# A change to a kernel

A Trainium2 kernel in raw Bass. Each change is traced through the code before it is run; then its result is given, and at the end why.

## The inputs

From the reference program:

~~~python
D_MODEL = 1024
BATCH = 1
SEQ = 512
DEPTH = 2
D_MIX = D_MODEL
W_CONV = D_MIX // 4
W_GLA = D_MIX // 4
W_MLA = D_MIX // 4
W_CFM = D_MIX // 4
SC_WIDTH = 3
GLA_HEADS = 4
GLA_DV = W_GLA // GLA_HEADS
GLA_DK = GLA_DV // 2
GLA_LOWRANK = 16
GLA_TAU = 16.0
GLA_CHUNK = 64
MLA_HEADS = 4
MLA_V_DIM = W_MLA // MLA_HEADS
MLA_NOPE = 64
MLA_ROPE = 32
MLA_Q_RANK = 256
MLA_KV_RANK = 128
ROPE_BASE = 10000.0
Q_BLOCK = 128
CFM_WIDTH = 31
D_FF = 2816
FFN_CONV_WIDTH = 3
DN_ALPHA = (2.0 * DEPTH) ** 0.25
DN_BETA = (8.0 * DEPTH) ** -0.25
EPS = 1e-5
SPLIT_SIZES = (
    W_CONV, W_CONV, W_CONV,
    GLA_HEADS * GLA_DK, GLA_HEADS * GLA_DK, W_GLA, W_GLA,
    GLA_LOWRANK, GLA_LOWRANK,
    MLA_Q_RANK, MLA_KV_RANK, MLA_ROPE,
    2 * W_CFM,
)
D_IN = sum(SPLIT_SIZES)
DEPTH_2 = 1
CTX_LEN = 256
GRID_W = 64
MIX_W = 2 * D_MODEL
SSD_HEADDIM = 64
SSD_W = 3 * MIX_W // 4
SSD_HEADS = SSD_W // SSD_HEADDIM
SSD_GROUPS = 4
SSD_HPG = SSD_HEADS // SSD_GROUPS
SSD_STATE = 128
def setup_inputs(seed=0):
    out = dict(first_inputs(seed))
    for name, value in second_inputs(seed + 1).items():
        if name != "x":
            out[name + "_2"] = value
    return out
def setup_inputs(seed=0):
    import zlib
    import numpy as np
    out = dict(_drawn_inputs(seed))
    spreads = {}
    factors = {'b_gla_a': 8.0,
     'g_gla_head': 6.704,
     'g_mla_q': 6.305,
     'g_mla_kv': 4.272,
     'g_cfm_ln': 5.17,
     'b_cfm_ln': 4.92,
     'g_branch': 3.417,
     'ctx_2': 7.158,
     'c_ctx_2': 8.0,
     'b_mod_2': 2.88,
     'norm1_w_2': 5.312,
     'norm2_w_2': 3.384,
     'conv_b_2': 21.996,
     'd_skip_2': 35.232,
     'ssd_norm_w_2': 6.205,
     'pool_scale_2': 2.799,
     'router_b_2': 6.975,
     'b1_2': 24.877,
     'b2_2': 64.0,
     'final_norm_w_2': 8.148}
    for name, (base, spread) in spreads.items():
        noise = np.random.default_rng([zlib.crc32(name.encode()), seed]).standard_normal(out[name].shape)
        drawn = base * np.exp(spread * noise) if base else spread * noise
        out[name] = jnp.asarray(drawn.astype(out[name].dtype))
    for name, factor in factors.items():
        out[name] = (out[name] * factor).astype(out[name].dtype)
    return out
~~~

## The kernel

This version passes the check below. Parts that the changes do not touch are left out, as marked.

~~~python
from contextlib import ExitStack
import numpy as np
import concourse.bass as bass
from concourse import mybir
P = 128
T = 512
TB = T // P
D = 1024
KD = D // P
DEPTH = 2
D_FF = 2816
KF = D_FF // P
HEADS = 4
# ... lines 14 to 18 left out
SUB = 16
# ... lines 20 to 35 left out
GW = HPG * HEAD_W
# ... lines 37 to 53 left out
TILE = 1024
# ... lines 55 to 72 left out
def offsets(spec, start=0):
    out, at = {}, start
# ... lines 75 to 84 left out
PROJ = ["a0", "a1", "gate0", "gate1", "misc", "ckv", "cq0", "cq1", "q", "k",
        "b0", "b1", "c0", "c1", "h0", "h1", "gg0", "gg1"]
SLOT = {n: i for i, n in enumerate(PROJ)}
class Count:
    def __init__(self, key, found, prefix=()):
        self.key, self.found, self.prefix, self.n = key, found, prefix, 0
    def note(self, *name):
        self.found[self.prefix + name] = (self.key, self.n)
# ... lines 93 to 101 left out
def build(nc, io, marks, found):
    with ExitStack() as ctx:
# ... lines 104 to 107 left out
        pe_done, act_done, dve_done = sem("pe_done"), sem("act_done"), sem("dve_done")
# ... lines 109 to 125 left out
        s_used = sem("weight_tile_used")
# ... lines 127 to 134 left out
        hT = sb("hT", [P, KD, T])
        x_at = -(-nc.sbuf_base // 32) * 32
        xT = sb("xT", [P, KD, T])
        sq = sb("sq", [P, KD, T])
# ... lines 139 to 153 left out
        def col(l, name, i=0):
            a = COMMON_AT[name][0] if l is None else at_ + l * LAYER_N + LAYER_AT[name][0]
            return cols[:, a + i:a + i + 1]
# ... lines 157 to 169 left out
        proj = rows(len(PROJ))
# ... lines 171 to 228 left out
        def squares(width):
            if width == T:
                return sq[:]
            return sq[:, 0:KD * width // T, :].rearrange("p k t -> p (k t)").rearrange("p (k t) -> p k t", t=width)
# ... lines 233 to 277 left out
        def when(*name):
            return marks[name][1] if marks is not None else 1
        def reached(*name):
            return (sems[marks[name][0]], marks[name][1]) if marks is not None else (pe_done, 1)
# ... lines 282 to 293 left out
        def _(sp):
            sp.dma_start(consts[:], io["consts"]).then_inc(s_in, 16)
            sp.dma_start(cols[:], io["cols"]).then_inc(s_in, 16)
            sp.dma_start(xT[:], io["x"].rearrange("p (k t) -> p k t", t=T)).then_inc(s_in, 16)
# ... lines 298 to 308 left out
            def load(e, t, signal, count):
                if t < 2 * KD:
                    src = io["w1"][bass.ds(e * KD + t % KD, 1)].rearrange("a p n -> p (a n)")
                    src = src[:, t // KD * TILE:(t // KD + 1) * TILE]
                else:
                    src = io["w2"][bass.ds(e * KD + t - 2 * KD, 1)].rearrange("a p n -> p (a n)")
                sp.wait_ge(signal, count)
                sp.dma_start(ring[:, t % RING, :], src).then_inc(s_tile[t % RING], 16)
# ... lines 317 to 337 left out
            sp.dma_start(io["out"].rearrange("p (k t) -> p k t", t=T), xT[:]).then_inc(s_out, 16)
            sp.wait_ge(s_out, 16)
        @block.gpsimd
        def _(pool):
# ... lines 342 to 349 left out
            for half in range(2):
                for at, name, n in ((0, "b1", 2 * D), (2 * D, "b2", D)):
                    pool.dma_start(biases_raw[half * 32:half * 32 + 32, at:at + n], io[name]).then_inc(s_bias, 16)
# ... lines 353 to 436 left out
        def _(pe):
            did = Count("pe", found)
            state = {"job": 0, "tile": 0, "pending": 0, "stream": 0, "mod": 0}
            holder = [None] * 8
            def bank(*name):
                b = state["job"] % 8
                state["job"] += 1
                if holder[b] is not None:
                    pe.wait_ge(*reached("free", *holder[b]))
                holder[b] = name
                found[("bank",) + name] = ("bank", b)
                return banks[b]
            def mm(out, l, r, start, stop, *full):
                ins = nc.tensor.matmul(out, l, r, start=start, stop=stop)
                if full:
                    ins.then_inc(pe_done, did.up(("full",) + full))
                elif state["pending"]:
                    ins.then_inc(s_used, state["pending"])
                    state["pending"] = 0
            def loaded(index):
                n = state["tile"]
                state["tile"] += 1
# ... lines 459 to 461 left out
            def tile():
                if state["stream"] == MOD_AT:
                    state["stream"] += 6 * KD
                state["stream"] += 1
                return loaded(state["stream"] - 1)
            def modulation(part):
                out = bank("mod", part)
                first, n = MOD_PARTS[part]
                assert state["mod"] == first
                pe.wait_ge(act_done, when("csil"))
                for m in range(n):
                    w = loaded(MOD_AT + first + m).rearrange("p (k m) -> p k m", m=P)
                    for k in range(KD):
                        mm(out[:, 2 * m:2 * m + 2], w[:, k, :], csil[:, 2 * k:2 * k + 2], k == 0, k == KD - 1,
                           *(("mod", part) if (m, k) == (n - 1, KD - 1) else ()))
                    used()
# ... lines 478 to 508 stand in the diff
                chunks(("kswap", l), lambda k: w[:, k, 32:128], lambda k: hT[:, k, :], KD, 96)
                used()
                for name in PROJ[5:10]:
                    project(("proj", l, name))
                w0 = tile().rearrange("p (k m) -> p k m", m=MIX)
                w1 = tile().rearrange("p (k m) -> p k m", m=MIX)
                for b in range(TB):
                    out = bank("gv", l, b)
                    for k in range(KD):
                        mm(out[:, 0:MIX], hT[:, k, b * P:(b + 1) * P], (w0 if k < 4 else w1)[:, k % 4, :],
                           k == 0, k == KD - 1, *(("gv", l, b) if k == KD - 1 else ()))
# ... lines 520 to 530 stand in the diff
                for b in range(TB):
                    mm(bank("mv", l, b)[:, 0:MIX], ckv[:, b * P:(b + 1) * P], wkv[:, MIX:2 * MIX], True, True,
                       "mv", l, b)
                pe.wait_ge(dve_done, when("normed", ("q", l), 1))
                for h in range(HEADS):
                    chunks(("qh", l, h), lambda k: wq[:, k, h * P:h * P + 96], lambda k: cq[:, k, :], 2, 96)
                    chunks(("qswap", l, h), lambda k: wq[:, k, h * P + 32:h * P + P], lambda k: cq[:, k, :], 2, 96)
                for d in range(2):
                    chunks(("la", l, d), lambda k: wkv[0:32, 2 * MIX + d * P:2 * MIX + (d + 1) * P],
                           lambda k: proj[0:32, SLOT["misc"], :], 1)
                used(2)
                def scores(i):
                    pe.wait_ge(dve_done, when("query", l, i // TB))
                    chunks(("score", l, i), lambda k: qc[0:96, i // TB, i % TB * P:(i % TB + 1) * P],
                           lambda k: kc[0:96, i // TB, :], 1)
                def values(name, vals, probs_of, h):
                    o = DV * (h % 2)
                    out = bank(*name)
                    for s in range(TB):
                        mm(out[o:o + DV, :], vals[:, s, h * DV:(h + 1) * DV], probs_of(s), s == 0, s == TB - 1,
# ... lines 551 to 555 left out
                for i in range(HEADS * TB):
# ... lines 557 to 559 left out
                    out = bank("turn", l, i)
# ... lines 561 to 567 left out
                for j in range(TB):
                    modulation(("gla", l, j))
                    for d in range(2):
                        pe.wait_ge(dve_done, when("kdec", l, j, d))
                        out = bank("gdiag", l, j, d)
                        for i in range(NSUB):
                            mm(out[:, i * 64:(i + 1) * 64], kdec[:, d, i, :], qdiag[:, d, j, i * 64:(i + 1) * 64],
# ... lines 575 to 578 left out
                    for h in range(HEADS):
                        out = bank("goff", l, j, h)
                        hp = slice(DK * h, DK * (h + 1))
                        if j > 0:
                            mm(out[:, 0:j * P], khat[hp, 1, j % 2, :], qhat[hp, 1, j % 2, 0:j * P], True, True,
                               *(("goff", l, j, h) if j == TB - 1 else ()))
# ... lines 585 to 590 stand in the diff
                for c in range(2):
                    norm(("gla", l, c), sq, c, 1, const("heads64"), center=False)
                modulation(("cfm", l))
                norm(("cfm", l), proj, 0, 2, ones_mix)
                for b in range(4):
                    norm(("branch", l, b), sq, 2 * b, 2, ones_mix, center=False)
                for b in range(4):
                    pe.wait_ge(dve_done, when("normed", ("branch", l, b), 1))
                for m in range(KD):
# ... lines 600 to 609 stand in the diff
                    for k in range(KF):
                        if k % 8 == 0:
                            w = tile().rearrange("p (k m) -> p k m", m=P)
                        if m == 0:
                            pe.wait_ge(dve_done, when("act_ff", l, k))
                        mm(out[:], w[:, k % 8, :], act_ff[:, k, :], k == 0, k == KF - 1,
# ... lines 616 to 621 stand in the diff
            norm(("x1",), None, 0, KD, ones_d, center=False)
            for k in range(KD):
                pe.wait_ge(act_done, when("norm_out", ("ctx1",), k))
                pe.wait_ge(act_done, when("norm_out", ("x1",), k))
            def turn(c):
                for kind, n, src in (("x", TB, conv_x[:, c % 2] if c < XC else b_t[:, c - XC]),
                                     ("c", CB, conv_c[:, c % 2])):
                    pe.wait_ge(act_done, when("conv_out", kind, c))
                    out = bank("tok", kind, c)
                    for b in range(n):
                        ins = nc.tensor.transpose(out[:, b * P:(b + 1) * P], src[:, b * P:(b + 1) * P], ident)
                    ins.then_inc(pe_done, did.up(("full", "tok", kind, c)))
            w = tile().rearrange("p (k m) -> p k m", m=P)
            out = bank("dt")
            for b in range(NB):
                src, o = (xT, b * P) if b < TB else (hc, (b - TB) * P)
                for k in range(KD):
                    mm(out[:, b * DT_W:(b + 1) * DT_W], src[:, k, o:o + P], w[:, k, 0:DT_W], k == 0, k == KD - 1,
                       *(("dt",) if (b, k) == (NB - 1, KD - 1) else ()))
            used()
            for c in range(XC + 2 * GROUPS):
                w = tile().rearrange("p (k m) -> p k m", m=P)
                chunks(("chan", "x", c), lambda k: w[:, k, :], lambda k: xT[:, k, :], KD)
                if c < XC + GROUPS:
                    chunks(("chan", "c", c), lambda k: w[:, k, :], lambda k: hc[:, k, :], KD, width=CTX)
# ... lines 647 to 658 left out
            for s, (d, kind, b) in enumerate(SCAN):
                if kind == "x":
# ... lines 661 to 678 left out
                    for g in range(GROUPS):
                        if g == 0:
                            pe.wait_ge(dve_done, when("state", SCAN_PREV[s]))
# ... lines 682 to 689 left out
                for g in range(GROUPS):
                    src = (btok if kind == "x" else bctx)[:, b, g * P:(g + 1) * P]
# ... lines 692 to 700 left out
            for g in range(4):
                w = tile().rearrange("p (k m) -> p k m", m=P)
                chunks(("pool", g), lambda k: w[:, k, :], lambda k: xT[:, k, :], KD)
                used()
            w = tile()
            for g in range(4):
                pe.wait_ge(dve_done, when("pooled", g))
                mm(bank("poolw", g)[:], w[:, g * P:(g + 1) * P], pooled[:, g % 2, :], True, True, "poolw", g)
# ... lines 709 to 711 left out
            for c in range(XC):
                out = bank("yt", c)
# ... lines 714 to 716 left out
            for m in range(KD):
                out = bank("out2", m)
                for k in range(XC + 4):
# ... lines 720 to 722 left out
                        pe.wait_ge(act_done, when("mixed", k))
                    mm(out[:], w[:, k % 8, :], mixed[:, k, :], k == 0, k == XC + 3,
# ... lines 725 to 737 stand in the diff
            for b in range(TB):
                for half in range(2):
                    out = bank("h2t", b, half)
                    for k in range(4):
                        ins = nc.tensor.transpose(out[:, k * P:(k + 1) * P],
                                                  xT[:, half * 4 + k, b * P:(b + 1) * P], ident)
                    ins.then_inc(pe_done, did.up(("full", "h2t", b, half)))
            pe.wait_ge(dve_done, when("chosen"))
            out = bank("rank")
            for b in range(TB + 1):
                for c in range(min(b + 1, TB)):
                    mm(out[:, b * EXPERTS:(b + 1) * EXPERTS], const("before") if c == b else ones, chosen[:, c, :],
                       c == 0, c == min(b, TB - 1), *(("rank",) if (b, c) == (TB, TB - 1) else ()))
            n_tiles = io["wstream"].shape[0]
            while state["stream"] < n_tiles:
                tile()
                used()
            for b in range(8):
                if holder[b] is not None:
                    pe.wait_ge(*reached("free", *holder[b]))
                    holder[b] = None
            nc.tensor.matmul(banks[0][:, 0:2], ident, ident[:, 0:2], start=True, stop=True)\
              .then_inc(s_used, state["pending"])
# ... lines 761 to 839 left out
            for m in range(KD):
                out = bank("sums", m)
# ... lines 842 to 844 left out
            norm(("final",), None, 0, KD, ones_d, center=False)
        @block.scalar
        def _(act):
            did = Count("act", found)
            norms = []
            def deviation(tag, eps="eps", width=T, scale=1.0):
                if len(norms) >= 2:
                    act.wait_ge(dve_done, when("normed_all", norms[-2]))
                out = rstd[:, len(norms) % 2, 0:width]
                norms.append(tag)
                act.wait_ge(pe_done, when("full", "var", tag))
                act.wait_ge(act_done, did.n)
# ... lines 857 to 883 stand in the diff
                    act.wait_ge(act_done, did.n)
                    nc.scalar.activation(proj[:, SLOT[name], :], bank_of("proj", l, name)[:], func,
                        **kw).then_inc(act_done, did.up(("free", "proj", l, name), ("proj", l, name)))
                keep("a0"), keep("a1"), keep("gate0", ACT.Sigmoid), keep("gate1", ACT.Sigmoid)
                keep("misc")
                for i, name in enumerate(("ckv", "cq0", "cq1")):
                    tag, k = (("kv", l), 0) if i == 0 else (("q", l), i - 1)
                    act.wait_ge(pe_done, when("full", "proj", l, name))
                    act.wait_ge(act_done, did.n)
                    nc.scalar.activation(sq[:, i, :], bank_of("proj", l, name)[:], ACT.Square).then_inc(act_done,
                        did.up(("square", tag, k)))
                    keep(name)
                act.wait_ge(pe_done, when("full", "proj", l, "q"))
                act.wait_ge(act_done, did.n)
                nc.scalar.activation(proj[:, SLOT["q"], :], bank_of("proj", l, "q")[:], ACT.Copy,
                    scale=DK ** -0.5).then_inc(act_done, did.up(("free", "proj", l, "q"), ("proj", l, "q")))
# ... lines 900 to 905 left out
                for name in PROJ[10:16]:
# ... lines 907 to 963 left out
                for j in range(TB):
# ... lines 965 to 986 left out
                    for h in range(HEADS):
                        act.wait_ge(pe_done, when("full", "goff", l, j, h))
                        src = bank_of("goff", l, j, h)
# ... lines 990 to 999 left out
                for h in range(HEADS):
                    o = DV * (h % 2)
                    act.wait_ge(pe_done, when("full", "yb", l, h))
                    src = bank_of("yb", l, h)
                    act.wait_ge(act_done, did.n)
                    nc.scalar.activation(proj[o:o + DV, SLOT["b0"] + h // 2, :], src[o:o + DV, :],
                        ACT.Copy).then_inc(act_done, did.up(("free", "yb", l, h)))
                act.wait_ge(act_done, did.n)
                for c in range(2):
                    act.wait_ge(act_done, did.n)
                    nc.scalar.activation(sq[:, c, :], proj[:, SLOT["b0"] + c, :], ACT.Square).then_inc(act_done,
# ... lines 1011 to 1015 left out
                for b, ready in enumerate((("ya", l), ("yb_gated", l), None, None)):
                    if ready:
                        act.wait_ge(dve_done, when(*ready))
                    else:
                        act.wait_ge(act_done, did.n)
                    for k in range(2):
                        act.wait_ge(act_done, did.n)
                        nc.scalar.activation(sq[:, 2 * b + k, :], y[:, 2 * b + k, :], ACT.Square).then_inc(act_done,
# ... lines 1024 to 1051 left out
            for tag, src, width in ((("ctx1",), hc, CTX), (("x1",), hT, T)):
                if width == T:
                    act.wait_ge(pe_done, when("full", "var", ("ctx1",)))
                for k in range(KD):
                    act.wait_ge(act_done, did.n)
                    nc.scalar.activation(squares(width)[:, k, :], src[:, k, :], ACT.Square).then_inc(act_done,
# ... lines 1058 to 1072 left out
            def to_tokens(c):
                for kind, n, xd, bd in (("x", TB, xtok, btok), ("c", CB, xctx, bctx)):
                    dst, o = (xd, c * P) if c < XC else (bd, (c - XC) * P)
                    act.wait_ge(pe_done, when("full", "tok", kind, c))
# ... lines 1077 to 1081 left out
            for c in range(XC + 2 * GROUPS):
                for kind, pad, width in (("x", pad_x, T), ("c", pad_c, CTX)):
                    if kind == "c" and c >= XC + GROUPS:
                        continue
                    if c >= 2:
                        act.wait_ge(dve_done, when("conv", kind, c - 2))
                    act.wait_ge(pe_done, when("full", "chan", kind, c))
                    act.wait_ge(act_done, did.n)
                    nc.scalar.activation(pad[:, c % 2, 2:width + 2], bank_of("chan", kind, c)[:, 0:width],
                        ACT.Copy).then_inc(act_done, did.up(("free", "chan", kind, c), ("chan_kept", kind, c)))
# ... lines 1092 to 1100 left out
            nc.scalar.activation(dt[:], dt[:], ACT.Ln, bias=const("ones")[:, 0:1]).then_inc(act_done,
# ... lines 1102 to 1143 left out
            for b in range(TB):
                act.wait_ge(dve_done, when("gated", (SSD_W // 512 - 1) * TB + b))
                act.wait_ge(act_done, did.n)
                nc.scalar.activation(sq[:, 0:3, :].rearrange("p k t -> p (k t)"), ytok[:, b, :], ACT.Square,
# ... lines 1148 to 1165 left out
            for c in range(XC):
                act.wait_ge(pe_done, when("full", "yt", c))
# ... lines 1168 to 1176 stand in the diff
            shifted(("x2",), xT, xT, KD, lambda k: modv[:, 3 * KD + k, 0:1])
            for b in range(TB):
# ... lines 1179 to 1197 left out
            act.wait_ge(dve_done, when("normed_all", ("x2",)))
# ... lines 1199 to 1253 left out
            for k in range(KD):
                act.wait_ge(dve_done, when("summed", k))
                nc.scalar.activation(sq[:, k, :], hT[:, k, :], ACT.Square).then_inc(act_done, did.up(("square",
# ... lines 1257 to 1259 left out
        def _(dve):
            did = Count("dve", found)
            norms = []
            def modulated(part):
                first, n = MOD_PARTS[part]
                dve.wait_ge(pe_done, when("full", "mod", part))
                nc.vector.tensor_tensor(modv[:, first:first + n, :],
                    bank_of("mod", part)[:, 0:2 * n].rearrange("p (m c) -> p m c", c=2),
                    col2("b_mod", first, n).unsqueeze(2).to_broadcast([P, n, 2]), ALU.add).then_inc(dve_done,
                    did.up(("free", "mod", part)))
            def inverse(tag, width=T):
                out = rstd[:, len(norms) % 2, 0:width]
# ... lines 1272 to 1274 left out
                dve.wait_ge(dve_done, did.n)
                return out
# ... lines 1277 to 1284 stand in the diff
                if ("mean", tag) in MOD_PARTS:
# ... lines 1286 to 1292 stand in the diff
                if ("var", tag) in MOD_PARTS:
                    modulated(("var", tag))
# ... lines 1295 to 1306 left out
            nc.vector.memset(padc[:], 0.0).then_inc(dve_done, did.up(("zeros",)))
            nc.vector.memset(pads[:], 0.0).then_inc(dve_done, did.up())
# ... lines 1309 to 1315 stand in the diff
            dve.wait_ge(dve_done, did.n)
            for out, shift in ((sin_t, 0.0), (cos_t, 0.25)):
# ... lines 1318 to 1342 left out
                dve.wait_ge(dve_done, did.n)
            dve.wait_ge(act_done, when("sines"))
# ... lines 1345 to 1353 stand in the diff
                for c in range(2):
                    dve.wait_ge(act_done, when("proj", l, f"gate{c}"))
                    dve.wait_ge(dve_done, did.n)
                    nc.vector.tensor_tensor(padc[:, c, 15:T + 15], proj[:, SLOT["a0"] + c, :], proj[:,
                        SLOT["gate0"] + c, :], ALU.mult).then_inc(dve_done, did.up())
                dve.wait_ge(dve_done, did.n)
                conv([proj[:, SLOT["a0"] + c, :] for c in range(2)], lambda c: padc[:, c], CFM_TAPS,
                     lambda c, j: col(l, "cfm_w", c * CFM_TAPS + j))
                did.note("norm_in", ("cfm", l))
                dve.wait_ge(act_done, when("proj", l, "misc"))
                dve.wait_ge(dve_done, did.n)
                nc.vector.tensor_tensor(turned[q, 0, :], proj[q, SLOT["misc"], :], cos_t[q, :],
# ... lines 1366 to 1375 left out
                for c in range(2):
                    dve.wait_ge(act_done, when("proj", l, f"h{c}"))
                    dve.wait_ge(dve_done, did.n)
                    nc.vector.tensor_tensor(pads[:, c, 1:T + 1], proj[:, SLOT["c0"] + c, :], proj[:, SLOT["h0"] + c,
                        :], ALU.mult).then_inc(dve_done, did.up())
                dve.wait_ge(dve_done, did.n)
                conv([y[:, c, :] for c in range(2)], lambda c: pads[:, c], 3, lambda c, j: col(l, "sc_w", c * 3 + j))
                dve.wait_ge(dve_done, did.n)
                for c in range(2):
                    dve.wait_ge(dve_done, did.n)
                    nc.vector.tensor_tensor(y[:, c, :], y[:, c, :], proj[:, SLOT["b0"] + c, :],
                        ALU.mult).then_inc(dve_done, did.up(("ya", l)))
# ... lines 1388 to 1393 stand in the diff
                    dve.wait_ge(dve_done, did.n)
                    nc.vector.tensor_tensor(turned[q, 0, :], src[q, :], cos_t[q, :], ALU.mult).then_inc(dve_done,
                        did.up())
                    nc.vector.tensor_copy(qc[0:NOPE, h, :], src[0:NOPE, :]).then_inc(dve_done, did.up(("free", "qh",
# ... lines 1398 to 1406 left out
                for d in range(2):
                    dve.wait_ge(pe_done, when("full", "la", l, d))
                    dve.wait_ge(dve_done, did.n)
                    nc.vector.tensor_scalar(z_la[:, d, :], bank_of("la", l, d)[:], col(l, "gla_b", d), None,
# ... lines 1411 to 1465 left out
                for j in range(TB):
# ... lines 1467 to 1473 left out
                    for d in range(2):
                        if 0 < (TB - 1 - j, j)[d]:
# ... lines 1476 to 1481 left out
                            nc.vector.tensor_tensor(qhat[:, d, j % 2, t0:t1], qhat[:, d, j % 2, t0:t1], proj[:,
                                SLOT["q"], t0:t1], ALU.mult).then_inc(dve_done, did.up(("qhat", l, j, d)))
                    modulated(("gla", l, j))
                    for d, mask in enumerate((const("upto"), const("after"))):
                        dve.wait_ge(pe_done, when("full", "gdiag", l, j, d))
                        src = bank_of("gdiag", l, j, d)[:].rearrange("p (i h t) -> p h i t", h=HEADS, t=SUB)
                        m = mask.rearrange("p (i t) -> p i t", t=SUB).unsqueeze(1).to_broadcast([P, HEADS, NSUB, SUB])
                        dve.wait_ge(dve_done, did.n)
                        nc.vector.tensor_tensor(dtmp[:, d].rearrange("p (h i t) -> p h i t", h=HEADS, t=SUB), src, m,
                            ALU.mult).then_inc(dve_done, did.up(("free", "gdiag", l, j, d)))
                    dve.wait_ge(dve_done, did.n)
                    for g, am in enumerate((amat01, amat23)):
# ... lines 1494 to 1496 left out
                            g * MIX:(g + 1) * MIX].rearrange("p (h t) -> p h t", h=2), ALU.add).then_inc(dve_done,
                            did.up())
# ... lines 1499 to 1504 stand in the diff
                    nc.vector.scalar_tensor_tensor(out=o, in0=o, scalar=col(l, "gla_head_g", c), in1=inverse(("gla",
                        l, c)), op0=ALU.mult, op1=ALU.mult).then_inc(dve_done, did.up(("normed_all", ("gla", l, c))))
                    dve.wait_ge(dve_done, did.n)
                    dve.wait_ge(dve_done, did.n)
                    nc.vector.tensor_tensor(y[:, 2 + c, :], o, proj[:, SLOT["gg0"] + c, :],
                        ALU.mult).then_inc(dve_done, did.up(("yb_gated", l)))
                centre(("cfm", l), proj, 2)
                modulated(("cfm", l))
                scaled(("cfm", l), proj, proj, 2, lambda k: col(l, "cfm_g", k))
                dve.wait_ge(act_done, when("norm_out", ("cfm", l), 1))
                for b in range(4):
                    scaled(("branch", l, b), yn[:, 2 * b:2 * b + 2, :], y[:, 2 * b:2 * b + 2, :], 2,
                           lambda k: col(l, "branch_g", 2 * b + k))
                for m in range(KD):
                    dve.wait_ge(pe_done, when("full", "mix", l, m))
# ... lines 1520 to 1526 stand in the diff
                dve.wait_ge(pe_done, when("full", "mix", l, KD - 1))
                nc.vector.memset(ubuf[:, :, 0:1], 0.0).then_inc(dve_done, did.up())
                nc.vector.memset(ubuf[:, :, T + 1:T + 2], 0.0).then_inc(dve_done, did.up(("pads_ff", l)))
                for c in range(KF):
                    for v in range(2):
# ... lines 1532 to 1535 left out
                        w = lambda j: col(l, "ffn_w", (v * KF + c) * FFN_TAPS + j)
# ... lines 1537 to 1554 left out
                for m in range(KD):
                    dve.wait_ge(pe_done, when("full", "down", l, m))
# ... lines 1557 to 1563 stand in the diff
            for i, (section, which, name) in enumerate(((1, 1, "norm1_w"), (1, 0, "norm1_w"), (4, 0, "norm2_w"))):
                dve.wait_ge(dve_done, did.n)
                nc.vector.scalar_tensor_tensor(out=gains[:, i, :], in0=modv[:, section * KD:(section + 1) * KD,
                    which], scalar=1.0, in1=col2(name, 0, KD), op0=ALU.add, op1=ALU.mult).then_inc(dve_done,
                    did.up())
# ... lines 1569 to 1575 stand in the diff
            nc.vector.memset(padc[:], 0.0).then_inc(dve_done, did.up())
            nc.vector.memset(pads[:], 0.0).then_inc(dve_done, did.up(("pads2",)))
            rms_scaled(("ctx1",), hc, hc, lambda k: gains[:, 0, k:k + 1], CTX)
            rms_scaled(("x1",), xT, hT, lambda k: gains[:, 1, k:k + 1])
# ... lines 1580 to 1588 left out
            def convolve(c):
                kinds = [("x", pad_x, conv_x, T), ("c", pad_c, conv_c, CTX)][:2 if c < XC + GROUPS else 1]
                for kind, pad, dst, width in kinds:
                    dve.wait_ge(act_done, when("chan_kept", kind, c))
# ... lines 1593 to 1632 left out
            for s, (d, kind, b) in enumerate(SCAN):
# ... lines 1634 to 1704 left out
                for g in range(GROUPS):
                    st = states[:, d, g * GW:(g + 1) * GW]
                    dve.wait_ge(pe_done, when("full", "st", s, g))
                    src = bank_of("st", s, g)[:, 0:GW]
                    if first:
                        dve.wait_ge(dve_done, did.n)
                        nc.vector.tensor_copy(st, src).then_inc(dve_done, did.up(("free", "st", s, g), ("state", s)))
                    else:
                        dve.wait_ge(dve_done, did.n)
                        nc.vector.tensor_tensor(st, st, src, ALU.add).then_inc(dve_done, did.up(("free", "st", s, g),
# ... lines 1715 to 1756 left out
            for m in range(KD):
                dve.wait_ge(pe_done, when("full", "out2", m))
# ... lines 1759 to 1765 stand in the diff
            nc.vector.memset(logits[:, :, EXPERTS:], NO_LOGIT).then_inc(dve_done, did.up())
            nc.vector.memset(sought[:, :, TOP_K:], NO_LOGIT).then_inc(dve_done, did.up())
# ... lines 1768 to 1803 left out
            src = bank_of("rank")
# ... lines 1805 to 1930 left out
            for m in range(KD):
                dve.wait_ge(pe_done, when("full", "sums", m))
                nc.vector.scalar_tensor_tensor(out=hT[:, m, :], in0=bank_of("sums", m), scalar=modv[:, 5 * KD + m, 0:1],
                    in1=hT[:, m, :], op0=ALU.mult, op1=ALU.add).then_inc(dve_done, did.up(("summed", m),
                    ("free", "sums", m)))
            rms_scaled(("final",), xT, hT, lambda k: col2("final_w", k))
# ... lines 1937 to 1948 stand in the diff
        first += n
    assert first == 6 * KD, first
# ... lines 1951 to 1981 left out
def layer_tiles(inp, l):
    w = inp["w_in"][l]
    zeros = lambda n: np.zeros((D, n), w.dtype)
    cut, at = {}, 0
# ... lines 1986 to 1999 left out
    up = np.zeros((P, 512), w.dtype)
# ... lines 2001 to 2055 left out
def kernel(**inputs):
# ... lines 2057 to 2059 left out
    def program(marks):
        nc = _bacc.Bacc("TRN2", target_bir_lowering=False, num_devices=1)
        io = {n: nc.dram_tensor(f"in_{n}", a.shape, mybir.dt.from_np(a.dtype), kind="ExternalInput").ap()
              for n, a in arrays.items()}
        io["out"] = nc.dram_tensor("out_h", (P, KD * T), F32, kind="ExternalOutput").ap()
# ... lines 2065 to 2071 left out
~~~

## The check

Each version is built for the chip and then run in the instruction-level simulator with its race detector on. The run must end, and the outputs must be finite and agree with the reference within bounds. A version can fail by a data race, a semaphore race, a deadlock, NaN or inf, wrong values, a read of memory that it has not written, or a refusal by the build. The simulator fills memory that was never written with NaN and refuses most reads of bytes that still belong to an earlier tile.

## Change 1, to the kernel above

~~~diff
--- before.py
+++ after.py
@@ -478,31 +478,37 @@
                 state["mod"] += n
             def used(n=1):
                 state["pending"] += n
-            def chunks(name, lhs, rhs, n, m=P, width=T):
+            def chunks(name, lhs, rhs, n, m=P, width=T, ready=None):
                 out = bank(*name)
                 for k in range(n):
+                    if ready:
+                        pe.wait_ge(*reached(*ready, k))
                     mm(out[0:m, 0:width], lhs(k), rhs(k), k == 0, k == n - 1, *(name if k == n - 1 else ()))
             def norm(tag, src, at, n, ones, center=True, width=T):
-                if center:
+                if center and tag[0] in ("in", "cfm"):
                     pe.wait_ge(dve_done, when("norm_in", tag))
                     chunks(("mean", tag), lambda k: ones, lambda k: src[:, k, :], n)
                 if ("mean", tag) in MOD_PARTS:
                     modulation(("mean", tag))
-                for k in range(n):
-                    pe.wait_ge(act_done, when("square", tag, k))
-                chunks(("var", tag), lambda k: ones, lambda k: squares(width)[:, at + k, :], n, width=width)
+                chunks(("var", tag), lambda k: ones, lambda k: squares(width)[:, at + k, :], n, width=width,
+                       ready=("square", tag))
                 if ("var", tag) in MOD_PARTS:
                     modulation(("var", tag))
-            def project(name):
+            def running(kind, tag, src, k, ready):
+                if k == 0:
+                    state[kind] = bank(kind, tag)
+                pe.wait_ge(*reached(*ready, k))
+                mm(state[kind][:], ones_d, src[:, k, :], k == 0, k == KD - 1, *((kind, tag) if k == KD - 1 else ()))
+            def project(name, ready=None):
                 w = tile().rearrange("p (k m) -> p k m", m=P)
-                chunks(name, lambda k: w[:, k, :], lambda k: hT[:, k, :], KD)
+                chunks(name, lambda k: w[:, k, :], lambda k: hT[:, k, :], KD, ready=ready)
                 used()
             pe.wait_ge(s_in, 16 * 5)
             ident, ones, ones_mix, ones_d = const("ident"), const("ones"), const("ones_mix"), const("ones_d")
             norm(("in",), xT, 0, KD, ones_d)
             for l in range(DEPTH):
-                pe.wait_ge(act_done, when("norm_out", ("in",) if l == 0 else ("ln2", l - 1), KD - 1))
-                for name in PROJ[:4]:
+                project(("proj", l, PROJ[0]), ready=("norm_out", ("in",) if l == 0 else ("ln2", l - 1)))
+                for name in PROJ[1:4]:
                     project(("proj", l, name))
                 w = tile().rearrange("p (k m) -> p k m", m=P)
                 chunks(("proj", l, "misc"), lambda k: w[:, k, :], lambda k: hT[:, k, :], KD)
@@ -520,11 +526,12 @@
                 used(2)
                 for name in PROJ[10:]:
                     project(("proj", l, name))
-                wq = tile().rearrange("p (k n) -> p k n", k=2)
-                wkv = tile()
                 norm(("kv", l), sq, 0, 1, ones, center=False)
                 norm(("q", l), sq, 1, 2, ones_mix, center=False)
                 ckv, cq = proj[:, SLOT["ckv"], :], proj[:, SLOT["cq0"]:SLOT["cq0"] + 2, :]
+                modulation(("kv", l))
+                wq = tile().rearrange("p (k n) -> p k n", k=2)
+                wkv = tile()
                 pe.wait_ge(dve_done, when("normed", ("kv", l), 0))
                 for h in range(HEADS):
                     chunks(("knope", l, h), lambda k: wkv[:, h * NOPE:(h + 1) * NOPE], lambda k: ckv, 1, NOPE)
@@ -585,6 +592,7 @@
                         if j < TB - 1:
                             mm(out[:, (j + 1) * P:T], khat[hp, 0, j % 2, :], qhat[hp, 0, j % 2, (j + 1) * P:T],
                                True, True, "goff", l, j, h)
+                modulation(("yb", l))
                 pe.wait_ge(dve_done, when("amat", l))
                 for h in range(HEADS):
                     values(("yb", l, h), vtok, lambda s: amat(h)[:, s, :], h)
@@ -600,10 +608,12 @@
                     w = tile().rearrange("p (k m) -> p k m", m=P)
                     chunks(("mix", l, m), lambda k: w[:, k, :], lambda k: yn[:, k, :], KD)
                     used()
+                    if m > 0:
+                        running("mean", ("ln1", l), xT, m - 1, ("norm_in", ("ln1", l)))
+                running("mean", ("ln1", l), xT, KD - 1, ("norm_in", ("ln1", l)))
                 norm(("ln1", l), xT, 0, KD, ones_d)
-                pe.wait_ge(act_done, when("norm_out", ("ln1", l), KD - 1))
                 for c in range(KF):
-                    project(("up", l, c, 0))
+                    project(("up", l, c, 0), ready=("norm_out", ("ln1", l)) if c == 0 else None)
                     project(("up", l, c, 1))
                 for m in range(KD):
                     out = bank("down", l, m)
@@ -616,6 +626,9 @@
                            *(("down", l, m) if k == KF - 1 else ()))
                         if k % 8 == 7 or k == KF - 1:
                             used()
+                    if m > 0:
+                        running("mean", ("ln2", l), xT, m - 1, ("norm_in", ("ln2", l)))
+                running("mean", ("ln2", l), xT, KD - 1, ("norm_in", ("ln2", l)))
                 norm(("ln2", l), xT, 0, KD, ones_d)
             assert state["mod"] == 6 * KD
             norm(("ctx1",), None, 0, KD, ones_d, center=False, width=CTX)
@@ -725,13 +738,15 @@
                        *(("out2", m) if k == XC + 3 else ()))
                     if k % 8 == 7:
                         used()
-            norm(("x2",), None, 0, KD, ones_d, center=False)
-            for k in range(KD):
-                pe.wait_ge(act_done, when("norm_out", ("x2",), k))
+                if m > 0:
+                    running("var", ("x2",), sq, m - 1, ("square", ("x2",)))
+            running("var", ("x2",), sq, KD - 1, ("square", ("x2",)))
             w = tile().rearrange("p (k m) -> p k m", m=P)
             out = bank("router")
             for b in range(TB):
                 for k in range(KD):
+                    if b == 0:
+                        pe.wait_ge(act_done, when("norm_out", ("x2",), k))
                     mm(out[:, b * EXPERTS:(b + 1) * EXPERTS], xT[:, k, b * P:(b + 1) * P], w[:, k, 0:EXPERTS],
                        k == 0, k == KD - 1, *(("router",) if (b, k) == (TB - 1, KD - 1) else ()))
             used()
@@ -857,27 +872,27 @@
                 nc.scalar.activation(out, bank_of("var", tag)[:, 0:width], ACT.Sqrt, bias=const(eps),
                     scale=scale).then_inc(act_done, did.up(("free", "var", tag), ("deviation", tag)))
             def layer_norm(tag, src, n):
+                act.wait_ge(act_done, did.n)
                 for k in range(n):
                     act.wait_ge(dve_done, when("centred", tag, k))
-                    act.wait_ge(act_done, did.n)
                     nc.scalar.activation(sq[:, k, :], src[:, k, :], ACT.Square).then_inc(act_done, did.up(("square",
                         tag, k)))
                 deviation(tag)
             def shifted(tag, src, dst, n, bcol, func=ACT.Identity):
+                act.wait_ge(act_done, did.n)
                 for k in range(n):
                     act.wait_ge(dve_done, when("normed", tag, k))
-                    act.wait_ge(act_done, did.n)
                     nc.scalar.activation(dst[:, k, :], src[:, k, :], func, bias=bcol(k)).then_inc(act_done,
                         did.up(("norm_out", tag, k)))
             act.wait_ge(s_in, 16 * 5)
             nc.scalar.activation(csil[:], col2("cond", 0, 16), ACT.Silu).then_inc(act_done, did.up(("csil",)))
+            layer_norm(("in",), xT, KD)
+            shifted(("in",), xT, hT, KD, lambda k: col(None, "ln_in_b", k))
             act.wait_ge(dve_done, when("angles"))
             act.wait_ge(act_done, did.n)
             nc.scalar.activation(sin_t[64:96, :], sin_t[64:96, :], ACT.Sin).then_inc(act_done, did.up())
             act.wait_ge(act_done, did.n)
             nc.scalar.activation(cos_t[64:96, :], cos_t[64:96, :], ACT.Sin).then_inc(act_done, did.up(("sines",)))
-            layer_norm(("in",), xT, KD)
-            shifted(("in",), xT, hT, KD, lambda k: col(None, "ln_in_b", k))
             for l in range(DEPTH):
                 def keep(name, func=ACT.Copy, **kw):
                     act.wait_ge(pe_done, when("full", "proj", l, name))
@@ -1168,9 +1183,8 @@
                 act.wait_ge(act_done, did.n)
                 nc.scalar.activation(mixed[:, c, :], bank_of("yt", c)[:], ACT.Copy, scale=col2("ssd_norm_w",
                     c)).then_inc(act_done, did.up(("free", "yt", c), ("mixed", c)))
-            act.wait_ge(dve_done, when("mixer_out"))
             for k in range(KD):
-                act.wait_ge(act_done, did.n)
+                act.wait_ge(dve_done, when("mixer_out", k))
                 nc.scalar.activation(sq[:, k, :], hT[:, k, :], ACT.Square).then_inc(act_done, did.up(("square",
                     ("x2",), k)))
             deviation(("x2",), "eps2")
@@ -1277,8 +1291,8 @@
             def centre(tag, src, n):
                 dve.wait_ge(pe_done, when("full", "mean", tag))
                 mean = bank_of("mean", tag)
+                dve.wait_ge(dve_done, did.n)
                 for k in range(n):
-                    dve.wait_ge(dve_done, did.n)
                     nc.vector.tensor_tensor(src[:, k, :], src[:, k, :], mean[:], ALU.subtract).then_inc(dve_done,
                         did.up(("centred", tag, k), *([("free", "mean", tag)] if k == n - 1 else [])))
             def scaled(tag, dst, src, n, gcol):
@@ -1286,7 +1300,6 @@
                     modulated(("mean", tag))
                 inv = inverse(tag)
                 for k in range(n):
-                    dve.wait_ge(dve_done, did.n)
                     nc.vector.scalar_tensor_tensor(out=dst[:, k, :], in0=src[:, k, :], scalar=gcol(k), in1=inv,
                         op0=ALU.mult, op1=ALU.mult).then_inc(dve_done, did.up(("normed", tag, k), *([("normed_all",
                         tag)] if k == n - 1 else [])))
@@ -1309,7 +1322,10 @@
             dve.wait_ge(s_in, 16 * 5)
             q = slice(64, 96)
             ang, turns = score[q, 0, :], score[q, 1, :]
+            did.note("norm_in", ("in",))
             nc.vector.tensor_copy(ang, pos_i[q, :]).then_inc(dve_done, did.up())
+            centre(("in",), xT, KD)
+            scaled(("in",), xT, xT, KD, lambda k: col(None, "ln_in_g", k))
             dve.wait_ge(dve_done, did.n)
             dve.wait_ge(dve_done, did.n)
             nc.vector.tensor_scalar(ang, ang, const("inv_freq")[q, :], None, ALU.mult).then_inc(dve_done, did.up())
@@ -1345,9 +1361,6 @@
             dve.wait_ge(dve_done, did.n)
             nc.vector.tensor_scalar(sin_t[q, :], sin_t[q, :], const("sin_sign")[q, :], None,
                 ALU.mult).then_inc(dve_done, did.up())
-            did.note("norm_in", ("in",))
-            centre(("in",), xT, KD)
-            scaled(("in",), xT, xT, KD, lambda k: col(None, "ln_in_g", k))
             for l in range(DEPTH):
                 dve.wait_ge(s_zero, 16)
                 dve.wait_ge(s_put, 16)
@@ -1388,6 +1401,7 @@
                 ckv, cq = proj[:, SLOT["ckv"]:SLOT["ckv"] + 1, :], proj[:, SLOT["cq0"]:SLOT["cq0"] + 2, :]
                 scaled(("kv", l), ckv, ckv, 1, lambda k: col(l, "mla_kv_g"))
                 scaled(("q", l), cq, cq, 2, lambda k: col(l, "mla_q_g", k))
+                modulated(("kv", l))
                 for h in range(HEADS):
                     dve.wait_ge(pe_done, when("full", "qh", l, h))
                     src = bank_of("qh", l, h)
@@ -1499,6 +1513,7 @@
                     dve.wait_ge(dve_done, did.n)
                 dve.wait_ge(act_done, when("amat_off", l))
                 nc.vector.memset(negmax[:, 0:1], 0.0).then_inc(dve_done, did.up(("amat", l)))
+                modulated(("yb", l))
                 for c in range(2):
                     o = proj[:, SLOT["b0"] + c, :]
                     dve.wait_ge(dve_done, did.n)
@@ -1520,7 +1535,7 @@
                     dve.wait_ge(dve_done, did.n)
                     nc.vector.scalar_tensor_tensor(out=xT[:, m, :], in0=hT[:, m, :], scalar=ALPHA, in1=bank_of("mix",
                         l, m)[:], op0=ALU.mult, op1=ALU.add).then_inc(dve_done, did.up(("free", "mix", l, m),
-                        ("norm_in", ("ln1", l))))
+                        ("norm_in", ("ln1", l), m)))
                 dve.wait_ge(dve_done, did.n)
                 centre(("ln1", l), xT, KD)
                 scaled(("ln1", l), xT, xT, KD, lambda k: col(l, "ln1_g", k))
@@ -1557,7 +1572,7 @@
                     dve.wait_ge(dve_done, did.n)
                     nc.vector.scalar_tensor_tensor(out=xT[:, m, :], in0=hT[:, m, :], scalar=ALPHA,
                         in1=bank_of("down", l, m)[:], op0=ALU.mult, op1=ALU.add).then_inc(dve_done, did.up(("free",
-                        "down", l, m), ("norm_in", ("ln2", l))))
+                        "down", l, m), ("norm_in", ("ln2", l), m)))
                 dve.wait_ge(dve_done, did.n)
                 centre(("ln2", l), xT, KD)
                 scaled(("ln2", l), xT, xT, KD, lambda k: col(l, "ln2_g", k))
@@ -1569,7 +1584,6 @@
             def rms_scaled(tag, dst, src, gain, width=T):
                 inv = inverse(tag, width)
                 for k in range(KD):
-                    dve.wait_ge(dve_done, did.n)
                     nc.vector.scalar_tensor_tensor(out=dst[:, k, :], in0=src[:, k, :], scalar=gain(k), in1=inv,
                         op0=ALU.mult, op1=ALU.mult).then_inc(dve_done, did.up(("normed", tag, k), *([("normed_all",
                         tag)] if k == KD - 1 else [])))
@@ -1759,7 +1773,7 @@
                 dve.wait_ge(dve_done, did.n)
                 nc.vector.scalar_tensor_tensor(out=hT[:, m, :], in0=bank_of("out2", m)[:], scalar=modv[:, 2 * KD + m,
                     0:1], in1=hT[:, m, :], op0=ALU.mult, op1=ALU.add).then_inc(dve_done, did.up(("free", "out2", m),
-                    ("mixer_out",)))
+                    ("mixer_out", m)))
             rms_scaled(("x2",), xT, hT, lambda k: gains[:, 2, k:k + 1])
             dve.wait_ge(pe_done, when("full", "out2", KD - 1))
             dve.wait_ge(dve_done, did.n)
@@ -1937,12 +1951,12 @@
 MOD_AT = DEPTH * (len(PROJ) + 4 + KD + 2 * KF + -(-KF // 8) * KD)
 MOD_PARTS = {}
 def _mod_parts():
-    spots = [(("mean", ("in",)), 3), (("var", ("in",)), 5)]
+    spots = []
     for l in range(DEPTH):
-        spots += [(("gla", l, j), n) for j, n in enumerate((4, 2, 2, 2))]
-        spots += [(("cfm", l), 2)]
-        for name in ("ln1", "ln2"):
-            spots += [(("mean", (name, l)), 2), (("var", (name, l)), 2)]
+        spots += [(("kv", l), 4)]
+        spots += [(("gla", l, j), n) for j, n in enumerate((8, 1, 1, 1))]
+        spots += [(("yb", l), 3), (("cfm", l), 4)]
+        spots += [(("var", (name, l)), 1) for name in ("ln1", "ln2")]
     first = 0
     for part, n in spots:
         MOD_PARTS[part] = (first, n)
~~~

### Trace

1. Hunks in order.
 - PE helpers: `chunks` gains `ready`; `norm` takes its mean only for "in"/"cfm"; new `running` accumulates into a bank held across other jobs; `project` gains `ready`.
 - PE layer: `wq`/`wkv` are taken after the kv and q norms and a new `modulation(("kv", l))`; new `modulation(("yb", l))`; `running` means in the mix and down loops; per-k waits for up.
 - PE x2: running var over `sq` in the out2 loop; per-k router waits.
 - ACT: self-waits hoisted in `layer_norm` and `shifted`; the "in" norm moves before the sines; x2 squares wait `mixer_out` per k.
 - DVE: self-waits hoisted or dropped in `centre`, `scaled`, `rms_scaled`; the "in" norm moves between the `ang` copy and its scaling; `modulated` for kv and yb; indexed `norm_in` and `mixer_out`.
 - Host: `_mod_parts` redistributed.

2. Modulation totals. Per layer: 4 + (8+1+1+1) + 3 + 4 + 1 + 1 = 24; two layers give 48 = 6*KD, so `assert first == 6 * KD` holds. PE order is kv, gla 0..3, yb, cfm, var ln1, var ln2, the order of `spots`, so `assert state["mod"] == first` holds each time. The DVE calls come in the same order: kv after `scaled(("q", l)...)`, gla in the j loop, yb after the amat memset, cfm after `centre`, then var inside `scaled`. The largest part is 8 tiles, 16 fp32 columns, inside a bank.

3. Tile ring order. `used()` counts tiles in consumption order. If `wq` and `wkv` had stayed before the kv modulation, its `used()` calls would have released them in place of its own tiles. The diff takes them after the modulation, and `used(2)` follows `la`. The modulation's last `used()` comes after its last matmul, so one release stays pending across the two `tile()` calls; the last `project` left the same one pending there before, so ring pressure is unchanged. The release goes out at the first non-full matmul, the k=0 of the two-step `qh` chunk. The body of `loaded` and the SP order are left out, but `loaded(MOD_AT + first + m)` was already interleaved irregularly.

4. Can a kv or yb bank deadlock? Let mod kv be job b. knope takes b+1..b+4 and mv takes b+5..b+8, so mv 3 waits for `("free", "mod", ("kv", l))`. DVE gives that after `scaled` q, which needs the q var matmuls, issued before the modulation. DVE waits for no mv before it. For yb, DVE reaches `modulated(("yb", l))` after amat, which needs goff, issued before. PE then waits amat, which DVE raises before it. No cycle.

5. `running` by hand, mix loop. mix 0 is job j, mix 1 is j+1; then k=0 takes the mean bank at j+2 after `("norm_in", ("ln1", l), 0)`. mix 2 is j+3 and mix 7 is j+8, reusing bank j once mix 0 is freed. The last call uses k=7 and raises `("full", "mean", tag)`. var is j+9. The var modulation, j+10, wants the mean bank and waits for `("free", "mean", tag)`; `centre` raises that before the squares PE has already waited for. Closed.
 The groups sit in different banks, so the start flag of a mix group does not clear the mean's bits (the Trainium skill's PSUM page limits clearing to one bank). Down has the same shape.

6. Does `running` race on xT? DVE writes `xT[:, m, :]`, PE reads m-1 after that index's mark. `centre` rewrites xT only after the full mean. Names match: `("norm_in", ("ln1", l), m)` on both sides, and the unindexed name remains only for in and cfm, both still noted. Before DVE overwrites xT in down, the last reader is `shifted` ln1, whose eight `norm_out` marks PE awaited in up 0.

7. Per-k `project`. Project 0 waits for k=0..7 in turn, so later projections need no wait. `("up", l, c, 1)` follows `("up", l, 0, 0)` on PE. The router waits all k in b=0. No earlier hT or xT chunk is read unmarked.

8. Dropped self-waits. The Trainium skill's VectorE page says program order does not make a read-after-write safe, so each one needs testing.
 - `centre`: one wait before the loop; iterations touch disjoint `src[:, k, :]`.
 - `scaled`: `inverse` ends with `dve.wait_ge(dve_done, did.n)`, covering the centred data and rstd; iterations are disjoint.
 - `rms_scaled`: same through `inverse`.
 - ACT `layer_norm` and `shifted`: one wait, then disjoint k; `deviation` waits `did.n`.
 - After `scaled` "in", `ang` is scaled only after two waits. `modulated` after `scaled` writes modv only, and reads its bank and the `b_mod` columns.

9. The moved "in" norm. ACT waits `centred`, DVE waits the mean; PE runs the norm with `s_in` met. DVE then waits deviation, ACT waits `normed`, and only afterwards angles; DVE waits sines last. No cycle. Norm order stays "in" first on both engines, so the rstd slots agree.
 Is `ang`, held in `score` across the norm, overwritten? The norm writes xT, sq, hT and rstd. `score` is allocated in left-out lines; an overlay on xT would already have spoiled x in the passing version, and hT is live in the layers. An overlay on sq cannot be excluded, and nothing printed shows one.

10. x2 squares. ACT now writes `sq[:, k, :]` while later out2 groups still read `mixed`. sq's own last ACT writers, the `ytok` squares in `sq[:, 0:3, :]`, are covered by the `did.n` wait before each `mixed` activation. hT chunk k is complete at `("mixer_out", k)` and is not rewritten meanwhile. Whether `mixed` shares bytes with sq stands in left-out lines; `x_at` marks some overlay at xT's address, its user not printed. This is the weakest place.

11. x2 banks. out2 0 is j, var is j+2, out2 7 is j+8, router j+9; the first h2t, j+10, waits `("free", "var", ("x2",))`, raised by `deviation`, which needs the full var issued before. `running("var", ("x2",), ...)` registers bank and full under the names `deviation` uses. `rms_scaled` x2 writes xT after pool's reads, through the var chain.

12. Weighing: counts, names, bank recycling and engine order all close. No fault follows from printed lines; the residual risk is a hidden overlay of sq with `mixed` or `score`. The riskiest new access is the early write of `sq[:, k, :]` during out2, ordered on its data by `act.wait_ge(dve_done, when("mixer_out", k))`. The forecast is a pass.

Verdict before the run: it passes the check (chance of passing: 72 in 100).

### Result

The version passed the check.

## Why change 1 passed

A near version failed with a data race:

~~~text
RaceCondition: Single-core race (core 0)
READ(sb_ring) without proper synchronization with prior op WRITE(sb_ring) that updates weight_slot5_loaded to 64, but this READ only waited on weight_slot5_loaded >= 48. The prior op is SDMA packets on HWDGE queue of SP (qSPDynamicHW) engines 0,1,2,3,4,5,6,7,8,9,10,11,12,13,14,15 (#35 on engine 0).
Prior Instruction I-131 :  SP DMACopy wait:S[weight_tile_used]>=22 out=[dt.float32@sb_ring_set+5120:[[8192, 128], [1, 1024]]] in=[dt.float32@in_wstream_set+26607616:[[1024, 128], [1, 1024]]] queue=qSPDynamicHW mode=Copy oob_is_err=True cce_op=AluOpType.bypass single_packet=False ant_dge_precooked=True  update:S[weight_slot5_loaded]+=16
[cut]
~~~

From that version to this one:

~~~diff
--- before.py
+++ after.py
@@ -527,10 +527,10 @@
                 for name in PROJ[10:]:
                     project(("proj", l, name))
-                wq = tile().rearrange("p (k n) -> p k n", k=2)
-                wkv = tile()
                 norm(("kv", l), sq, 0, 1, ones, center=False)
                 norm(("q", l), sq, 1, 2, ones_mix, center=False)
                 ckv, cq = proj[:, SLOT["ckv"], :], proj[:, SLOT["cq0"]:SLOT["cq0"] + 2, :]
                 modulation(("kv", l))
+                wq = tile().rearrange("p (k n) -> p k n", k=2)
+                wkv = tile()
                 pe.wait_ge(dve_done, when("normed", ("kv", l), 0))
                 for h in range(HEADS):
~~~

The weak place is weight ring order. `used()` passes no tile name: it only adds to `state["pending"]`, which a later matmul adds to `weight_tile_used`, so releases must follow the order of `tile()` calls. `modulation(("kv", l))` releases its own tiles, so `wq` and `wkv`, held until `used(2)`, must be taken after it. The moved `wq = tile()...` and `wkv = tile()` do that.

The near version took them first. In layer 0 the calls give 4 tiles, 1 for misc and kswap, 5, 2 and 8: tiles 0 to 19, then `wq` 20 and `wkv` 21. The message fits 8 slots of 1024 floats: slot 5 holds tiles 5, 13, 21, 29. Tile 21 is its third fill, 48, and the next makes 64.

Source offset 26607616 is 203 tiles of 131072. `MOD_AT` is 196, so this is modulation tile 7, the stream's tile 29. Its load waits for 22 releases. Twenty came from the projections and two from modulation tiles, while `wkv` was still to be read. The reader is not named; likely a `wkv` matmul such as `knope`.

In this version modulation takes 20 to 23, `wq` 24 and `wkv` 25, released in order. The rule comes from the code; the message confirms it.

On a chip. No chip run of this version is shown, and a pass in the simulator leaves that open.

The trace in hindsight. The forecast was right. Step 3 decided it: it saw that earlier `wq` and `wkv` calls would let the modulation's `used()` release them "in place of its own tiles", which is the near version's race. Step 3 left the body of `loaded` and the SP order open, as those lines are left out; the message's waits and offsets fit a count-based ring of 8. Step 12 ranked the early `sq` write in out2 as riskiest, while the near version failed in the ring. The doubts in steps 9 and 10, that `sq` might share bytes with `score` or `mixed`, rested on left-out allocations; the pass settles them for the simulator only.

To carry over. When a change puts a self-releasing run of tiles beside tiles held for longer, and releases are only counted, check that tiles are taken in the order in which they are released, numbering them through the ring.
